# A change to a kernel

A Trainium2 kernel in raw Bass. Each change is traced through the code before it is run; then its result is given, and at the end why.

## The inputs

From the reference program:

~~~python
D_MODEL = 2048
BATCH = 1
SEQ = 256
DEPTH = 2
CHUNK = 64
N_META = 16
N_MIXERS = 2
N_S5_LAYERS = (DEPTH + 1) // 2
N_ATT_LAYERS = DEPTH // 2
EPS = 1e-6
S5_WIDTH = D_MODEL // 2
S5_GROUP = 16
S5_GROUPS = S5_WIDTH // S5_GROUP
S5_STATE = 64
DT_MIN = 1e-3
DT_MAX = 1e-1
HEAD_DIM = 64
N_HEADS = D_MODEL // HEAD_DIM
N_KV = N_HEADS // 8
GQA = N_HEADS // N_KV
Q_WIDTH = N_HEADS * HEAD_DIM
KV_WIDTH = N_KV * HEAD_DIM
WINDOW = 128
WINDOW_CHUNKS = WINDOW // CHUNK
REL_BUCKETS = 32
REL_MAX_DIST = 128
D_FF = 4 * D_MODEL
kernel_name = "hybrid_s5_swa_sink_streaming_trunk"
~~~

The reference program's inputs, by name, type and shape:

~~~text
x: float32 [1, 256, 2048]
meta_tokens: float32 [16, 2048]
norm_mix_gain: float32 [2, 2048]
norm_mlp_gain: float32 [2, 2048]
s5_w_in: float32 [1, 2048, 1024]
s5_log_dt: float32 [1, 64]
s5_a_re: float32 [1, 64, 64]
s5_a_im: float32 [1, 64, 64]
s5_b_re: float32 [1, 64, 64, 16]
s5_b_im: float32 [1, 64, 64, 16]
s5_c_re: float32 [1, 64, 16, 64]
s5_c_im: float32 [1, 64, 16, 64]
s5_d: float32 [1, 1024]
s5_w_glu: float32 [1, 1024, 1024]
s5_b_glu: float32 [1, 1024]
s5_w_out: float32 [1, 1024, 2048]
attn_w_qkv: float32 [1, 2048, 2560]
attn_q_gain: float32 [1, 64]
attn_k_gain: float32 [1, 64]
attn_sinks: float32 [1, 32]
attn_w_o: float32 [1, 2048, 2048]
rel_bias_table: float32 [32, 32]
mlp_w1: float32 [2, 2048, 8192]
mlp_w2: float32 [2, 8192, 2048]
~~~

## The kernel

This version passes the check below. Parts that the changes do not touch are left out, as marked.

~~~python
import math
from contextlib import ExitStack
import numpy as np
import concourse.bass as bass
from concourse import mybir
F32, F32R, I32 = mybir.dt.float32, mybir.dt.float32r, mybir.dt.int32
ACT, ALU, AX = mybir.ActivationFunctionType, mybir.AluOpType, mybir.AxisListType
D, NMETA, SEQ = 2048, 16, 256
L = NMETA + SEQ
KT = D // 128
EPS = 1e-6
WIDTH, GROUPS, GCH, STATE = D // 2, 64, 16, 64
CT = WIDTH // 128
PAIRS = GROUPS // 2
CHUNKS = L // 2
HD, NH, NKV = 64, 32, 4
CHUNK, NC = 64, SEQ // 64
HEADS = NH // NKV
KEYS = 2 * CHUNK + NMETA
RING = 4
N_IN = 16
H_GLU, H_OUT, H_MLP0 = 0, 8, 24
H_QKV = H_MLP0 + 256
H_WO = H_QKV + 40
H_MLP1 = H_WO + 32
H_END = H_MLP1 + 256
G_GLU, G_OUT, G_MLP0 = 0, 2, 6
G_QKV = G_MLP0 + 48
G_WO = G_QKV + 5
# ... lines 30 to 35 stand in the diff
MAGIC = 12582912.0
MAGIC12 = MAGIC / 4096
V_GAIN, V_D, V_BGLU, V_QG, V_KG, NVEC = 0, 64, 72, 80, 81, 82
REL0 = L - 1
NREL = REL0 + CHUNK
NEG = -1.0e30
def shape_constants():
    p = np.arange(128)
    c = np.zeros((128, 6, 128), np.float32)
    c[:, 0] = np.eye(128)
    c[:, 1] = 1.0
    c[:, 2] = (p[:, None] // 64 == p[None] // 64) / 64.0
    c[:, 3] = p[:, None] // 64 == (p[None] // 16) % 2
    c[:, 4] = p[:, None] // 32 == p[None] // 32
    c[:, 5, 0:17] = 8 * np.arange(17)
    c[:, 5, 17:25] = np.arange(8)
    c[:, 5, 32:40] = p[:, None] // 16 == np.arange(8)[None]
    rel = np.arange(NREL) - REL0
    n = np.abs(rel)
    far = np.log(np.maximum(n, 1).astype(np.float32) / np.float32(8)) / np.float32(math.log(16))
    far = np.minimum(8 + (far * np.float32(8)).astype(np.int32), 15)
    bucket = np.where(rel > 0, 16, 0) + np.where(n < 8, n, far)
    onehot = (np.arange(32)[:, None] == bucket[None]).astype(np.float32)
    return c.reshape(128, 768), np.ascontiguousarray(onehot)
def trunk(nc, x, meta, g_mix, g_mlp, w_in, log_dt, a_re, a_im, b_re, b_im, c_re, c_im, d_skip,
          w_glu, b_glu, w_out, w_qkv, q_gain, k_gain, sinks, w_o, rel_table, w1, w2,
          consts, onehot, out):
    ctx = ExitStack()
    sems = {}
    def sem(name):
        if name not in sems:
            sems[name] = ctx.enter_context(nc.semaphore(name))
        return sems[name]
    def sb(name, shape, dt=F32):
        return ctx.enter_context(nc.sbuf_tensor(name, shape, dt))
    def at(offset, name, shape, dt=F32):
        with ExitStack() as st:
            if offset:
                st.enter_context(nc.sbuf_tensor(f"below_{name}", [128, offset // 4], F32))
            return st.enter_context(nc.sbuf_tensor(name, shape, dt))
    BY_CHUNK = [[1, 2], [2, CHUNKS]]
    BOTH = [[0, 2], [1, 4 * CHUNKS]]
    def twice(table, i):
        return view(table[:, 4 * i:4 * i + 4, :], BOTH)
    def by_pair(t):
        if not isinstance(t, bass.AP):
            t = t[:, :, :]
        return t.rearrange("p k (a c) -> p k a c", a=4)
    def view(ap, dims):
        return bass.AP(ap.tensor, ap.offset, [list(ap.ap[0])] + [list(d) for d in dims])
    with ctx:
        h = sb("h", [128, KT, L])
        raw = sb("raw", [128, RING, 2, 512])
        cst = sb("cst", [128, 6, 128])
        vecs = sb("vecs", [128, NVEC])
        hbglu = sb("hbglu", [128, 8])
        sinkb = sb("sinkb", [128, NH])
        var = sb("var", [128, L])
        rs0 = sb("rs0", [128, L])
        rstd = sb("rstd", [128, L])
        acc = ctx.enter_context(nc.psum_tensor("acc", [128, 8, 512], F32))
        ident, ones, block64 = cst[:, 0, :], cst[:, 1, :], cst[:, 2, :]
        mask2, mask32 = cst[:, 3, :], cst[:, 4, :]
        steps, mask8 = cst[:, 5, 0:25], cst[:, 5, 32:40]
        HG, A0, AR, WS = 0, 34816, 52224, 139264
        whi = at(WS, "whi", [128, RING, 2, 512], F32R)
        wlo = at(WS + 16384, "wlo", [128, RING, 2, 512], F32R)
        hg_hi = at(HG, "hg_hi", [128, KT, L], F32R)
        hg_lo = at(HG + 17408, "hg_lo", [128, KT, L], F32R)
        a_hi = at(A0, "a_hi", [128, CT, L], F32R)
        a_lo = at(A0 + 8704, "a_lo", [128, CT, L], F32R)
        rbuf = at(AR, "rbuf", [128, 4, L])
        asq = at(AR + 4352, "asq", [128, 4, L])
        sqb = at(AR + 8704, "sqb", [128, 4, L])
        ssq = at(AR + 13056, "ssq", [128, 4, L])
        hg = at(HG, "hg", [128, KT, L])
        wb = at(HG + 17408, "wb", [128, CT, 2, 2, 128])
        gt = at(HG + 17408, "gt", [128, CT, 2, L], F32R)
        g_hi, g_lo = gt[:, :, 0, :], gt[:, :, 1, :]
        u = at(A0, "u", [128, CT, L])
# ... lines 116 to 124 left out
        tb = at(AR + 29440, "tb", [128, 2, CHUNKS])
# ... lines 126 to 180 left out
        s_raw = [sem(f"raw_landed{k}") for k in range(RING)]
        block = ctx.enter_context(nc.Block())
        def half(h0, i):
            return h0 if i is None else h0 + 32 * i
        def load_half(sp, h0, i, src):
            if h0 >= RING:
                sp.wait_ge(sem("lo_split"), half(h0 - RING + 1, i))
            else:
                sp.wait_ge(sem("in_used"), N_IN - RING + h0 + 1)
            sp.dma_start(raw[:, h0 % RING, :, :], src).then_inc(s_raw[h0 % RING], 16)
        def split_hi(act, h0, i=None):
            k = h0 % RING
            n = 16 * ((N_IN + h0) // RING + 1)
            act.wait_ge(s_raw[k], n if i is None else n + 16 * (32 // RING) * i)
            if h0 >= RING:
                act.wait_ge(sem("half_used"), half(h0 - RING + 1, i))
            nc.scalar.activation(whi[:, k, :, :], raw[:, k, :, :], ACT.Copy).then_inc(sem("hi_split"), 1)
        def split_lo(dve, h0, i=None):
            k = h0 % RING
            dve.wait_ge(sem("hi_split"), half(h0 + 1, i))
            nc.vector.tensor_tensor(wlo[:, k, :, :], raw[:, k, :, :], whi[:, k, :, :],
                                    ALU.subtract).then_inc(sem("lo_split"), 1)
        def mm_half(pe, h0, i, bset, xh, xl, kt, cols, first, last, packed=False):
            pe.wait_ge(sem("lo_split"), half(h0 + 1, i))
            k, n_tok = h0 % RING, cols.stop - cols.start
            for n in range(4):
                for t in range(2):
                    for j, (w, xx) in enumerate(((whi, xh), (whi, xl), (wlo, xh))):
                        o = acc[:, bset + n // 2, SEQ * (n % 2):SEQ * (n % 2 + 1)] if packed \
                            else acc[:, 4 * bset + n, 0:n_tok]
                        m = nc.tensor.matmul(o, w[:, k, t, 128 * n:128 * n + 128], xx[:, kt + t, cols],
                                             start=first and t == 0 and j == 0 and not (packed and n % 2),
                                             stop=last and t == 1 and j == 2, skip_group_check=packed)
            m.then_inc(sem("half_used"), 1)
        ALLT, REAL = slice(0, L), slice(NMETA, L)
        def mm_group(pe, h0, i, g0, gi, xh, xl, halves, cols, ready=None):
            if g0 >= 2:
                pe.wait_ge(sem("group_out"), g0 - 1 if gi is None else g0 - 1 + 6 * gi)
            for j in range(halves):
                if ready:
                    ready(j)
                mm_half(pe, h0 + j, i, g0 % 2, xh, xl, 2 * j, cols, j == 0, j == halves - 1)
# ... lines 223 to 231 left out
                                 ACT.Square).then_inc(sem("sq_ready"), 1)
        def norm_dve(dve, k, g, cols):
            dve.wait_ge(sem("hg_hi_ready"), 4 * (k - 1) + g + 1)
            for t in range(4 * g, 4 * g + 4):
                last = nc.vector.scalar_tensor_tensor(
                    out=gained[k][1][:, t, cols], in0=h[:, t, cols],
                    scalar=vecs[:, V_GAIN + 16 * k + t:V_GAIN + 16 * k + t + 1],
                    in1=gained[k][0][:, t, cols], op0=ALU.mult, op1=ALU.subtract)
            last.then_inc(sem("hg_ready"), 1)
            dve.wait_ge(sem("sq_ready"), 4 * (k - 1) + g + 1)
            nc.vector.tensor_reduce(out=ssq[:, g, cols], in_=sqb[:, :, cols].rearrange("p t n -> p n t"),
                                    axis=AX.X, op=ALU.add).then_inc(sem("ssq_ready"), 1)
        def norm_pe(pe, k, bank, cols):
            n = cols.stop - cols.start
            for g in range(4):
                pe.wait_ge(sem("ssq_ready"), 4 * (k - 1) + g + 1)
                m = nc.tensor.matmul(acc[:, bank, 0:n], ones, ssq[:, g, cols], start=g == 0, stop=g == 3)
            m.then_inc(sem("stat_ready"), 1)
        chain = [0]
        def link(ins):
            chain[0] += 1
            ins.then_inc(sem("dve_chain"), 1)
            nc.vector.wait_ge(sem("dve_chain"), chain[0])
        def newton(y, v, t):
            link(nc.vector.scalar_tensor_tensor(out=t, in0=v, scalar=-0.5, in1=y, op0=ALU.mult, op1=ALU.mult))
            link(nc.vector.tensor_tensor(t, t, y, ALU.mult))
            link(nc.vector.scalar_tensor_tensor(out=y, in0=t, scalar=1.5, in1=y, op0=ALU.add, op1=ALU.mult))
        def norm_rstd_dve(dve, k, cols):
            n = cols.stop - cols.start
            bank = STAT_BANK[k]
            dve.wait_ge(sem("stat_ready"), k + 1)
            nc.vector.tensor_scalar(var[:, cols], acc[:, bank, 0:n], 1.0 / D, EPS, ALU.mult,
                                    ALU.add).then_inc(sem("var_ready"), 1)
            dve.wait_ge(sem("rs0_ready"), k + 1)
            link(nc.vector.tensor_copy(rstd[:, cols], rs0[:, cols]))
            newton(rstd[:, cols], var[:, cols], rs0[:, cols])
        def norm_rstd_act(act, k, cols):
            act.wait_ge(sem("var_ready"), k + 1)
            nc.scalar.activation(rs0[:, cols], var[:, cols], ACT.Ln).then_inc(sem("ln_ready"), 1)
            act.wait_ge(sem("ln_ready"), k + 1)
            nc.scalar.activation(rs0[:, cols], rs0[:, cols], ACT.Exp, scale=-0.5).then_inc(sem("rs0_ready"), 1)
        STAT_BANK = [4, 4 * ((G_MLP0 + 1) % 2), 4 * ((G_QKV + 1) % 2), 4 * ((G_MLP1 + 1) % 2)]
        def mlp_pe(pe, H, G, layer, c, cols):
            h0, g0 = H + 32 * c, G + 6 * c
            atok = slice(0, cols.stop - cols.start)
            k = 1 + 2 * layer
            for g in range(2):
                def ready(j):
                    if c == 0 and g == 0 and j % 2 == 0:
                        pe.wait_ge(sem("hg_ready"), 4 * (k - 1) + j // 2 + 1)
                    if c == 0 and g == 0 and j == 6:
                        pe.wait_ge(sem("group_out"), g0)
                        norm_pe(pe, k, STAT_BANK[k], cols)
                if c == 0 and g == 1:
                    pe.wait_ge(sem("var_ready"), k + 1)
                mm_group(pe, h0 + 8 * g, None, g0 + g, None, *gained[k], 8, cols, ready)
            for g in range(4):
                def ready(j):
                    if g == 0 and j % 2 == 0:
                        pe.wait_ge(sem("a_ready"), 16 * layer + 2 * c + j // 2 + 1)
                mm_group(pe, h0 + 16 + 4 * g, None, g0 + 2 + g, None, a_hi, a_lo, 4, atok, ready)
        def mm_wide(pe, h0, bset, kt, first, last):
            pe.wait_ge(sem("lo_split"), h0 + 1)
            k = h0 % RING
            for n in range(4):
                for t in range(2):
                    cols = slice(128 * n, 128 * n + 128)
                    nc.tensor.matmul(acc[:, 4 * bset + n, :], whi[:, k, t, cols], hg3[:, :, kt + t, REAL],
                                     start=first and t == 0, stop=False, skip_group_check=True)
                    m = nc.tensor.matmul(acc[:, 4 * bset + n, 0:SEQ], wlo[:, k, t, cols], hg3_hi[:, kt + t, REAL],
                                         start=False, stop=last and t == 1, skip_group_check=True)
            m.then_inc(sem("half_used"), 1)
        def mlp1_pe(pe, c):
            h0, g0 = H_MLP1 + 32 * c, G_MLP1 + 6 * c
            for g in range(2):
                def ready(j):
                    if c == 0 and g == 0 and j % 2 == 0:
                        pe.wait_ge(sem("hg_ready"), 8 + j // 2 + 1)
                    if c == 0 and g == 0 and j == 6:
                        pe.wait_ge(sem("group_out"), g0)
# ... lines 312 to 343 stand in the diff
            k = 1 + 2 * layer
            def a_count(m):
                return 16 * layer + 2 * c + m if i is None else 16 * layer + m + 2 * i
            def low(g):
                dve.wait_ge(sem("a_hi_ready"), a_count(g + 1))
# ... lines 349 to 355 stand in the diff
                    dve.wait_ge(sem("half_used"), half(h0 + j + 1, i))
                    src = acc[:, 4 * ((g0 + ends) % 2):4 * ((g0 + ends) % 2) + 4, 0:n]
                    if ends < 2:
                        if layer or ends or i is not None or c:
                            dve.wait_ge(sem("a_sq_ready"), a_count(ends))
                        if layer:
                            dve.wait_ge(sem("low_part"), a_count(ends) - 15)
                            nc.vector.tensor_tensor(rbuf[:, :, 0:n], rbuf[:, :, 0:n], src,
                                                    ALU.add).then_inc(sem("both_parts"), 1)
                            dve.wait_ge(sem("both_parts"), a_count(ends) - 15)
                            src = rbuf[:, :, 0:n]
                        nc.vector.scalar_tensor_tensor(
                            out=rbuf[:, :, 0:n], in0=src, scalar=0.0,
                            in1=view(rstd[:, cols], [[0, 4], [1, n]]),
                            op0=ALU.max, op1=ALU.mult).then_inc(sem("group_out"), 1)
                    else:
# ... lines 372 to 378 stand in the diff
                        if layer and i is None and c == 0:
                            nc.vector.tensor_copy(dst, src).then_inc(sem("group_out"), 1)
                        else:
                            nc.vector.tensor_tensor(dst, dst, src, ALU.add).then_inc(sem("group_out"), 1)
                if h0 + j + RING < H_END:
                    split_lo(dve, h0 + j + RING, i)
                if ends in (0, 1):
                    low(ends)
                if last_chunk and ends is not None and ends >= 2 and layer == 0:
                    norm_dve(dve, 2, ends - 2, ALLT)
        def bias_load(eng, k):
            bd = bias_dram
            if k < 2:
                eng.dma_start(bias_w[64 * k:64 * k + 64, :, :],
                              bass.AP(bd.tensor, REL0 - 2 * CHUNK + 1,
                                      [[1, 64], [NREL, NH], [1, 128]])).then_inc(sem("bias_landed"), 16)
            else:
                pr, par = (k - 2) // 2, k % 2
                first = REL0 - NMETA - CHUNK * (2 * pr + par + 1) + 1
                eng.dma_start(bias_m[64 * par:64 * par + 64, pr, :, :],
                              bass.AP(bd.tensor, first, [[1, 64], [NREL, NH], [1, NMETA]])).then_inc(sem("bias_landed"), 16)
        def mlp_act(act, H, G, layer, c, i, cols, last_chunk):
# ... lines 401 to 407 stand in the diff
                    split_hi(act, h0 + j + RING, i)
                if layer == 0 and c == 0 and i is None and j in BIAS_AFTER:
                    if j == BIAS_AFTER[0]:
                        act.wait_ge(sem("bias_stored"), 16)
                        act.wait_ge(sem("g_ready"), CT)
                    bias_load(act, BIAS_AFTER.index(j))
                if ends in (0, 1):
                    cnt = 16 * layer + ends + (2 * c if i is None else 2 * i)
                    if layer:
                        low = 4 * ((g0 + ends) % 2)
                        act.wait_ge(sem("half_used"), half(h0 + j + 1, i))
                        act.wait_ge(sem("a_sq_ready"), cnt)
                        nc.scalar.activation(rbuf[:, :, 0:n], acc[:, low:low + 4, n:2 * n],
                                             ACT.Copy).then_inc(sem("low_part"), 1)
                    act.wait_ge(sem("group_out"), g0 + ends + 1 if i is None else g0 + ends + 1 + 6 * i)
                    if layer or c or ends or i is not None:
                        act.wait_ge(sem("a_ready"), cnt)
                    nc.scalar.activation(asq[:, :, 0:n], rbuf[:, :, 0:n], ACT.Square).then_inc(sem("a_sq_ready"), 1)
                    act.wait_ge(sem("a_sq_ready"), cnt + 1)
                    nc.scalar.activation(a_hi[:, 4 * ends:4 * ends + 4, 0:n], asq[:, :, 0:n],
                                         ACT.Copy).then_inc(sem("a_hi_ready"), 1)
                if last_chunk and ends is not None and ends >= 2 and layer == 0:
                    norm_act(act, 2, ends - 2, ALLT, (sem("group_out"), g0 + ends + 1))
        SIN_FULL = 6.283185
        (ARE, AIM, LDT, DT, LRE, LIM, MAG, F1, SH, SN, BRE, NBIM, BIM, FRE, NFIM, FIM, AR2, NAI2, AI2, MAGT, FH, FL,
         T0, T1, T2, T3, T4) = range(27)
        ANGLE_PART = [slice(0, 8), slice(8, PAIRS)]
        def P(k):
            return prm[:, k, :]
        def raw_in(k):
            return raw[:, k, :, :].rearrange("p t (a n) -> p (t a) n", a=2)
        @block.sync
        def _(sp):
            for b in range(4):
                for tb in range(2):
                    sp.dma_start(xs[:, tb, 512 * b:512 * b + 512],
                                 x[0, 128 * tb:128 * tb + 128, 512 * b:512 * b + 512]).then_inc(sem(f"x_landed{b}"), 16)
                if b == 0:
                    sp.dma_start(ms[:, :], meta).then_inc(sem("ms_landed"), 16)
            for part, b in enumerate((b_re, b_im)):
                sp.dma_start(braw[:, part, :], b[0].rearrange("(q g) p c -> q (g p c)", g=2)).then_inc(sem("b_landed"), 16)
            for g in range(4):
                for j in range(4):
                    k = 4 * g + j
                    if k >= RING:
                        sp.wait_ge(sem("in_used"), k - RING + 1)
                    src = w_in[0][512 * j:512 * j + 512, 256 * g:256 * g + 256]
                    sp.dma_start(raw_in(k % RING), src.rearrange("(t p) n -> p t n", p=128)).then_inc(s_raw[k % RING], 16)
            def stream(h0, w, n_groups, halves, col0=0):
                for g in range(n_groups):
                    for j in range(halves):
                        src = w[256 * j:256 * j + 256, col0 + 512 * g:col0 + 512 * g + 512]
                        load_half(sp, h0 + halves * g + j, None, src.rearrange("(t p) n -> p t n", p=128))
            def stream_mlp(H, layer):
                with sp.Fori(0, 8) as c:
                    for g in range(2):
# ... lines 464 to 473 stand in the diff
            stream(H_QKV, w_qkv[0], 1, 8, D)
            stream(H_QKV + 8, w_qkv[0], 4, 8)
            for k, (g, j) in enumerate(WO_ORDER):
                src = w_o[0, 256 * j:256 * j + 256, 512 * g:512 * g + 512]
                load_half(sp, H_WO + k, None, src.rearrange("(t p) n -> p t n", p=128))
            stream_mlp(H_MLP1, 1)
            for g in range(4):
                sp.wait_ge(sem("group_out"), G_MLP1 + 44 + g + 1)
                sp.dma_start(out[0].rearrange("(b p) n -> p b n", p=128)[:, :, 512 * g:512 * g + 512],
                             out_rows[:, :, 512 * g:512 * g + 512]).then_inc(sem("out_landed"), 16)
            sp.wait_ge(sem("out_landed"), 4 * 16)
        @block.tensor
        def _(pe):
            tr = nc.tensor.transpose
            pe.wait_ge(sem("cst_landed"), 16)
            pe.wait_ge(sem("gain_landed"), 16)
            tr(acc[:, 5, 0:KT], vrow[0:KT, :], ident[0:KT, 0:KT]).then_inc(sem("gain_tr"), 1)
            pe.wait_ge(sem("dt_spread"), 1)
            for k in range(3):
                m = tr(acc[:, 4, PAIRS * k:PAIRS * (k + 1)], prow[:, k, :], ident[0:PAIRS, 0:PAIRS])
            m.then_inc(sem("par_tr"), 1)
            def x_unit(n):
                if n == 0:
                    pe.wait_ge(sem("ms_landed"), 16)
                if n % 2 == 0:
                    pe.wait_ge(sem(f"x_landed{n // 2}"), 32)
                if n >= 2:
                    pe.wait_ge(sem("x_out"), n - 1)
                for t in range(2):
                    k, bank = 2 * n + t, 2 * (n % 2) + t
                    tr(acc[:, bank, 0:NMETA], ms[:, 128 * k:128 * k + 128], ident[0:NMETA, 0:NMETA])
                    for tb in range(2):
                        m = tr(acc[:, bank, NMETA + 128 * tb:NMETA + 128 * tb + 128],
                               xs[:, tb, 128 * k:128 * k + 128], ident)
                m.then_inc(sem("x_tr"), 1)
            for n in range(6):
                x_unit(n)
            pe.wait_ge(sem("b_landed"), 32)
            pe.wait_ge(sem("par_out"), 1)
            for part in range(2):
                if part:
                    pe.wait_ge(sem("gain_out"), 1)
                for c in range(GCH):
                    m = tr(acc[:, 4 + part, PAIRS * c:PAIRS * (c + 1)], braw[:, part, c::GCH],
                           ident[0:PAIRS, 0:PAIRS])
                m.then_inc(sem("b_tr"), 1)
            x_unit(6)
            x_unit(7)
            for part in range(2):
                pe.wait_ge(sem(f"c_landed{part}"), 16 * 8)
                pe.wait_ge(sem("bt_out"), part + 1)
                for t in range(4):
                    m = tr(acc[:, 4 + part, 128 * t:128 * t + 128], craw[:, part, t, :], ident)
                m.then_inc(sem("c_tr"), 1)
            IN_BANK = [6, 0, 6, 6]
            def in_half(g, j):
                k = 4 * g + j
                if g == 0:
                    pe.wait_ge(sem("hg0_ready"), 2 * j + 2)
                if g == 1 and j == 0:
                    pe.wait_ge(sem("x_out"), 8)
                if g >= 2 and j == 0:
                    pe.wait_ge(sem("u_out"), 1 if g == 2 else 3)
                pe.wait_ge(s_raw[k % RING], 16 * (k // RING + 1))
                for n in range(2):
                    for t in range(4):
                        m = nc.tensor.matmul(acc[:, IN_BANK[g] + n, 0:L], raw_in(k % RING)[:, t, 128 * n:128 * n + 128],
                                             hg[:, 4 * j + t, :], start=j == 0 and t == 0, stop=j == 3 and t == 3)
                m.then_inc(sem("in_used"), 1)
            in_half(0, 0)
            in_half(0, 1)
            pe.wait_ge(sem("dssq_ready"), 1)
            pe.wait_ge(sem("cc_out"), 1)
            for tb in range(2):
                nc.tensor.matmul(acc[:, 4, NMETA + 128 * tb:NMETA + 128 * tb + 128], ones, dssq[:, tb, :],
                                 start=True, stop=True, skip_group_check=True)
            nc.tensor.matmul(acc[:, 4, 0:NMETA], ones[0:NMETA, :], dssq[0:NMETA, 2, 0:NMETA], start=True, stop=True,
                             skip_group_check=True).then_inc(sem("stat_ready"), 1)
            in_half(0, 2)
            in_half(0, 3)
# ... lines 554 to 580 left out
            def responses():
                pe.wait_ge(sem("wb_ready"), 4)
                pe.wait_ge(sem("dg_ready"), 1)
                for power in range(2):
                    for i in range(CT):
                        o = acc[:, 4 + power, 64 * i:64 * i + 64]
                        if power == 0:
                            nc.tensor.matmul(o, ident, dg[:, i, :], start=i == 0, stop=False, skip_group_check=True)
                        for part in range(2):
                            m = nc.tensor.matmul(o, bp[:, power, part, 128 * i:128 * i + 128],
                                                 cc[:, part, 4 * i:4 * i + 4, :],
                                                 start=power == 1 and part == 0 and i == 0, stop=part == 1,
                                                 skip_group_check=True)
                m.then_inc(sem("kd_tr"), 1)
            def s5_in(i):
# ... lines 596 to 600 left out
                for part in range(2):
                    for r in range(2):
                        for a in range(4):
                            rows = slice(32 * a, 32 * a + 32)
                            m = nc.tensor.matmul(acc[:, a, CHUNKS * part:CHUNKS * (part + 1)],
                                                 wb[rows, i, 1 - r, part, :], u[rows, i, r::2],
                                                 start=part == 0 and r == 0, stop=r == 1,
                                                 skip_group_check=True)
                m.then_inc(sem("v_ready"), 1)
            def s5_out(i):
                bank = 4 + i % 2
# ... lines 612 to 615 left out
                for r, power, s in ((0, 0, 0), (1, 1, 0), (1, 0, 1)):
                    nc.tensor.matmul(acc[:, bank, CHUNKS * r:CHUNKS * (r + 1)], kd[:, power, i, :],
                                     u[:, i, s::2], start=r == 0, stop=False, skip_group_check=True)
# ... lines 619 to 622 left out
                for r in range(2):
                    for part, zz, k in ((0, zc, 0), (1, zc, 1), (1, zs, 0), (0, zs, 1)):
                        for a in range(4):
                            m = nc.tensor.matmul(
                                acc[32 * a:32 * a + 32, bank, CHUNKS * r + 1:CHUNKS * (r + 1)],
                                ca[:, r, part, i, 32 * a:32 * a + 32], zz[i % 2][:, k, CHUNKS * a:CHUNKS * (a + 1) - 1],
                                start=False, stop=zz is zs and k == 1, skip_group_check=True)
# ... lines 630 to 648 left out
            for g in range(4):
# ... lines 650 to 652 left out
                mm_group(pe, H_OUT + 4 * g, None, G_OUT + g, None, a_hi, a_lo, 4, ALLT, ready)
            for c in range(8):
                mlp_pe(pe, H_MLP0, G_MLP0, 0, c, ALLT)
            def kv_stats():
                pe.wait_ge(sem("group_out"), G_QKV + 1)
# ... lines 658 to 666 left out
            def q_stat(n):
# ... lines 668 to 670 left out
                for pr in range(2):
                    for t in range(4):
                        m = nc.tensor.matmul(acc[:, 7, 8 * pr + 2 * t:8 * pr + 2 * t + 2],
                                             qsq[:, t, 128 * pr:128 * pr + 128], block64[:, 0::64],
                                             start=True, stop=True, skip_group_check=True)
                m.then_inc(sem("q_stat"), 1)
            def scores(s):
# ... lines 678 to 682 left out
                for t in range(4):
                    nc.tensor.matmul(acc[:, 6, 32 * t:32 * t + 32], qn[:, t, 128 * pr:128 * pr + 128],
                                     kk[:, n, :, 0:NMETA], start=True, stop=True, skip_group_check=True)
                for t in range(4):
                    for cp in range(2):
                        c = 2 * pr + cp
                        m = nc.tensor.matmul(acc[64 * cp:64 * cp + 64, 4 + t // 2, 256 * (t % 2):256 * (t % 2) + 256],
                                             qn[:, t, CHUNK * c:CHUNK * c + CHUNK],
                                             kk[:, n, :, NMETA + CHUNK * c:NMETA + CHUNK * c + 128],
                                             start=True, stop=True, skip_group_check=True)
# ... lines 693 to 704 left out
            def values(s):
# ... lines 706 to 709 left out
                for par in range(2):
                    rows = slice(64 * par, 64 * par + 64)
                    for cp in range(2):
                        o = acc[rows, 7, :].rearrange("p (t c q) -> p t c q", t=4, c=2)[:, :, cp, :]
                        nc.tensor.matmul(o, vw[:, 2 * pr + cp, n, :],
                                         ptw[:, par::2, CHUNK * cp:CHUNK * cp + CHUNK],
                                         start=cp == 0, stop=False, skip_group_check=True)
                    for t in range(4):
                        m = nc.tensor.matmul(acc[rows, 7, 128 * t:128 * t + 128], vm[:, n, 2 * t + par, :],
                                             ptm[:, :], start=False, stop=True, skip_group_check=True)
# ... lines 720 to 734 left out
            for g in range(5):
# ... lines 736 to 739 left out
                if g >= 1:
                    pe.wait_ge(sem("group_out"), G_QKV + g)
                if g == 2:
                    pe.wait_ge(sem("kv_read"), 1)
                def ready(j):
                    if g == 0 and j % 2 == 0:
                        pe.wait_ge(sem("hg_ready"), 4 + j // 2 + 1)
                    if g == 0 and j == 6:
                        pe.wait_ge(sem("group_out"), G_QKV)
# ... lines 749 to 760 left out
            for k, (g, j) in enumerate(WO_ORDER):
                if j == 0:
                    if g == 0:
                        pe.wait_ge(sem("group_out"), G_WO)
                    if g == 1:
                        pe.wait_ge(sem("s_read"), 8)
                    if g == 2:
                        pe.wait_ge(sem("group_out"), G_WO + 1)
                if g == 0 and j % 2 == 0:
                    pe.wait_ge(sem("o_ready"), j // 2 + 1)
                mm_half(pe, H_WO + k, None, WO_BANK[g], o_hi, o_lo, 2 * j, slice(0, SEQ), j == 0, j == 7, True)
# ... lines 772 to 776 left out
        def _(act):
# ... lines 778 to 793 left out
            def turns(src, dst_half, dst_full, ready, done):
                act.wait_ge(sem(ready), 1)
                nc.scalar.activation(dst_full, src, ACT.Sin, scale=SIN_FULL)
                nc.scalar.activation(dst_half, src, ACT.Sin, scale=SIN_FULL / 2).then_inc(sem(done), 1)
            def spread(dst, src, ready, n, done):
                act.wait_ge(sem(ready), n)
                for part in range(2):
                    for g in range(2):
                        ps = slice(64 * g, 64 * g + 64)
                        op = nc.scalar.activation(dst[ps, part, :].rearrange("p (q g c) -> p q g c", g=2, c=GCH)[:, :, g, :],
                                                  src[ps, part, :, :], ACT.Copy)
# ... lines 805 to 866 left out
            for i in range(CT):
                act.wait_ge(sem("y_ready"), i + 1)
                nc.scalar.activation(tb[:, :, :], y_of(i), ACT.Square, scale=math.sqrt(0.044715)).then_inc(sem("ysq_ready"), 1)
                act.wait_ge(sem("t_made"), i + 1)
                nc.scalar.activation(thb[:, :, :], tb[:, :, :], ACT.Tanh, scale=math.sqrt(2 / math.pi)).then_inc(sem("th_ready"), 1)
# ... lines 872 to 878 left out
            for j in range(8):
                split_hi(act, H_GLU + j + RING)
                if j % 4 == 3:
                    g = j // 4
                    act.wait_ge(sem("half_used"), H_GLU + j + 1)
# ... lines 884 to 889 left out
                    act.wait_ge(sem("group_out"), G_GLU + g + 1)
                    nc.scalar.activation(a_hi[:, 4 * g:4 * g + 4, :], rbuf[:, :, :], ACT.Copy,
                                         scale=0.5).then_inc(sem("z_hi_ready"), 1)
            for j in range(16):
                split_hi(act, H_OUT + j + RING)
                if j % 4 == 3:
                    norm_act(act, 1, j // 4, ALLT, (sem("group_out"), G_OUT + j // 4 + 1))
# ... lines 897 to 905 left out
            def q_squares(n):
                act.wait_ge(sem("group_out"), G_QKV + 2 + n)
# ... lines 908 to 931 left out
            def out_hi(n):
                act.wait_ge(sem("o_out"), 2 * n + 2)
                if n == 0:
                    act.wait_ge(sem("half_used"), H_WO)
# ... lines 936 to 948 left out
            for j in range(40):
# ... lines 950 to 955 left out
                split_hi(act, H_QKV + j + RING)
                g = j // 8
                if j == 7:
                    act.wait_ge(sem("group_out"), G_QKV + 1)
# ... lines 960 to 969 left out
            for j in range(32):
                split_hi(act, H_WO + j + RING)
# ... lines 972 to 976 left out
                if j in WO_ENDS:
                    norm_act(act, 3, WO_ENDS[j], REAL, (sem("group_out"), G_WO + WO_ENDS[j] + 1))
# ... lines 979 to 983 left out
        def _(pool):
# ... lines 985 to 990 left out
            rows = [(V_GAIN + 16 * k, (g_mix, g_mlp)[k % 2][k // 2].rearrange("(a b) -> a b", b=128)) for k in (1, 2, 3)]
            rows += [(V_D, d_skip[0].rearrange("(a b) -> a b", b=128)),
                     (V_BGLU, b_glu[0].rearrange("(a b) -> a b", b=128))]
            for part, c in enumerate((c_re, c_im)):
                for t in range(4):
                    for g in range(2):
                        src = c[0].rearrange("(t q g) c p -> t g q c p", t=4, g=2)[t, g]
                        pool.dma_start(craw[:, part, t, 64 * g:64 * g + 64], src).then_inc(sem(f"c_landed{part}"), 16)
            for r0, src in rows:
                pool.dma_start(vrow[r0:r0 + src.shape[0], :], src).then_inc(sem("vec_landed"), 16)
# ... lines 1001 to 1005 left out
            pool.dma_start(sinkb[:, :], bass.AP(sinks.tensor, sinks.offset, [[0, 128], [1, NH]])).then_inc(sem("sink_landed"), 16)
# ... lines 1007 to 1044 left out
        def _(dve):
# ... lines 1046 to 1053 left out
            def exp_exact(dst, src):
                x_, k_, r_, q_ = P(T0), P(T1), P(T2), P(T3)
                link(ts(x_, src, -87.0, 88.0, ALU.max, ALU.min))
# ... lines 1057 to 1068 left out
            def to_nearest(dst, src, magic=MAGIC):
                link(ts(dst, src, magic, magic, ALU.add, ALU.subtract))
# ... lines 1071 to 1119 left out
            def scale(dst, src, re, im, sign, done):
# ... lines 1121 to 1123 left out
                tt(dst[:, :, :, :], src[:, :, :, :], f_re, ALU.mult)
                link(tt(btmp[:, :, :, :], src[:, ::-1, :, :], f_im, ALU.mult))
# ... lines 1126 to 1213 left out
            def s5_cubic(i):
                dve.wait_ge(sem("ysq_ready"), i + 1)
                stt(out=tb[:, :, :], in0=tb[:, :, :], scalar=1.0, in1=y_of(i), op0=ALU.add,
# ... lines 1217 to 1249 left out
            for j in range(8):
                split_lo(dve, H_GLU + j + RING)
                if j % 4 == 3:
# ... lines 1253 to 1258 left out
                    stt(out=rbuf[:, :, :], in0=rbuf[:, :, :], scalar=1.0, in1=asq[:, :, :],
                        op0=ALU.add, op1=ALU.mult).then_inc(sem("group_out"), 1)
                    dve.wait_ge(sem("z_hi_ready"), g + 1)
                    stt(out=a_lo[:, 4 * g:4 * g + 4, :], in0=rbuf[:, :, :], scalar=0.5,
                        in1=a_hi[:, 4 * g:4 * g + 4, :], op0=ALU.mult, op1=ALU.subtract).then_inc(sem("z_ready"), 1)
            def residual(G, g, cols):
                n = cols.stop - cols.start
                dst = h[:, 4 * g:4 * g + 4, cols]
                tt(dst, dst, acc[:, 4 * ((G + g) % 2):4 * ((G + g) % 2) + 4, 0:n], ALU.add).then_inc(sem("group_out"), 1)
            for j in range(16):
                if j % 4 == 3:
                    dve.wait_ge(sem("half_used"), H_OUT + j + 1)
                    residual(G_OUT, j // 4, ALLT)
                split_lo(dve, H_OUT + j + RING)
# ... lines 1273 to 1319 left out
            def out_low(n):
                dve.wait_ge(sem("o_hi_ready"), n + 1)
                rows = (slice(None), slice(4 * n, 4 * n + 4))
                tt(o_lo[rows], o_sb[rows], o_hi[rows], ALU.subtract).then_inc(sem("o_ready"), 1)
# ... lines 1324 to 1335 left out
            for j in range(40):
# ... lines 1337 to 1339 left out
                if j % 8 == 7:
                    dve.wait_ge(sem("half_used"), H_QKV + j + 1)
                    b = 4 * ((G_QKV + g) % 2)
                    if g == 0:
                        tt(kvb[:, :, :], acc[:, b:b + 4, 0:L], view(rstd[:, :], [[0, 4], [1, L]]),
                           ALU.mult).then_inc(sem("group_out"), 1)
                        dve.wait_ge(sem("group_out"), G_QKV + 1)
# ... lines 1347 to 1351 left out
                    else:
                        if g > 1:
                            dve.wait_ge(sem("s_ready"), 2 * g - 2)
                        tt(qn[:, :, :].rearrange("p t (c q) -> p (t c) q", q=CHUNK)[:, :, ::-1],
                           acc[:, 0:2, :].rearrange("p b (c q) -> p (b c) q", q=CHUNK),
                           view(rstd[:, REAL], [[0, 4], [1, SEQ]]), ALU.mult).then_inc(sem("group_out"), 1)
                    if g == 4:
                        out_low(0)
                split_lo(dve, H_QKV + j + RING)
# ... lines 1361 to 1369 left out
                if j == 10:
                    dve.wait_ge(sem("k_root"), 1)
                    newton(ky[:, :, :], kv_[:, :, :], ksq[:, :, :])
                    for n in range(NKV):
                        ps = slice(64 * (n % 2), 64 * (n % 2) + 64)
                        for dst, src in ((slice(0, NMETA), slice(0, NMETA)), (slice(NMETA + CHUNK, None), slice(NMETA, L))):
                            op = stt(out=kk[ps, n, n % 2, dst], in0=kvb[ps, n // 2, src], scalar=vecs[ps, V_KG:V_KG + 1],
                                     in1=ky[ps, n // 2, src], op0=ALU.mult, op1=ALU.mult)
# ... lines 1378 to 1382 left out
            for j in range(32):
                if j in WO_ENDS:
                    g = WO_ENDS[j]
                    dve.wait_ge(sem("half_used"), H_WO + j + 1)
                    dst = h[:, 4 * g:4 * g + 4, REAL]
                    tt(dst, dst, acc[:, WO_BANK[g]:WO_BANK[g] + 2, :].rearrange("p b (t n) -> p (b t) n", t=2),
                       ALU.add).then_inc(sem("group_out"), 1)
                split_lo(dve, H_WO + j + RING)
# ... lines 1391 to 1417 left out
~~~

## The check

Each version is built for the chip and then run in the instruction-level simulator with its race detector on. The run must end, and the outputs must be finite and agree with the reference within bounds. A version can fail by a data race, a semaphore race, a deadlock, NaN or inf, wrong values, a read of memory that it has not written, or a refusal by the build. The simulator fills memory that was never written with NaN and refuses most reads of bytes that still belong to an earlier tile. The race detector takes semaphore waits and drains, with what follows from them, as order. Queue order serves between TensorE's matmuls and transposes, except in the row-tile case below; on another engine it does not order a compute instruction's write after an earlier compute instruction's read, whatever the distance. It also counts as data races, when nothing orders them, two engines on one PSUM bank and 32-partition quadrant, reads included; two matmuls from different row tiles of one tiling mode into one bank and quadrant; and two Pool instructions in which different Q7 cores both read or both write the same 16 partitions, the cores being counted from each operand's start partition. A wait on an engine's compute instruction covers its earlier compute instructions. Most reads of SBUF or PSUM bytes last written under another tensor's name are refused, padding included.

## Change 1, to the kernel above

~~~diff
--- before.py
+++ after.py
@@ -30,6 +30,10 @@
 G_MLP1 = G_WO + 4
 WO_ORDER = [(g, j) for g in (0, 1) for j in range(6)] + [(g, j) for g in (0, 1) for j in (6, 7)] \
     + [(g, j) for g in (2, 3) for j in range(8)]
+W2_ORDER = [(0, 0), (0, 1), (1, 0), (1, 1), (0, 2), (0, 3), (1, 2), (1, 3)] + [(g, j) for g in (2, 3) for j in range(4)]
+W2_BANK = [4, 6, 0, 2]
+ENDS = ({7: 0, 15: 1, 19: 2, 23: 3, 27: 4, 31: 5},
+        {7: 0, 15: 1, **{16 + k: 2 + g for k, (g, j) in enumerate(W2_ORDER) if j == 3}})
 WO_ENDS = {WO_ORDER.index((g, 7)): g for g in range(4)}
 WO_BANK = [0, 4, 0, 2]
 BIAS_AFTER = (9, 12, 17, 20, 24, 28)
@@ -312,32 +316,32 @@
                         norm_pe(pe, 3, STAT_BANK[3], REAL)
                 if c == 0 and g == 1:
                     pe.wait_ge(sem("var_ready"), 4)
-                pe.wait_ge(sem("group_out"), g0 + g - 1)
+                pe.wait_ge(sem("group_out"), g0 + (2 * g - 2 if c else g - 1))
                 for j in range(8):
                     ready(j)
                     mm_wide(pe, h0 + 8 * g + j, (g0 + g) % 2, 2 * j, j == 0, j == 7)
-            for g in range(4):
-                bank = 4 * ((g0 + 2 + g) % 2)
-                pe.wait_ge(sem("group_out"), g0 + 1 + g)
-                if c == 0:
+            for kk_, (g, j) in enumerate(W2_ORDER):
+                bank = W2_BANK[g]
+                if j == 0:
+                    pe.wait_ge(sem("group_out"), g0 + 1 + g // 2)
+                if j == 0 and c == 0:
                     for tb in range(2):
                         for t in range(4):
                             nc.tensor.matmul(acc[:, bank + tb, 128 * t:128 * t + 128],
                                              h[:, 4 * g + t, NMETA + 128 * tb:NMETA + 128 * tb + 128], ident,
                                              start=t == 0, stop=False, skip_group_check=True)
-                for j in range(4):
-                    if g == 0 and j % 2 == 0:
-                        pe.wait_ge(sem("a_ready"), 16 + 2 * c + j // 2 + 1)
-                    pe.wait_ge(sem("lo_split"), h0 + 16 + 4 * g + j + 1)
-                    k = (h0 + 16 + 4 * g + j) % RING
-                    for t in range(2):
-                        for tb in range(2):
-                            rows = slice(128 * tb, 128 * tb + 128)
-                            for n, (xx, w) in enumerate(((a_hi, whi), (a_lo, whi), (a_hi, wlo))):
-                                m = nc.tensor.matmul(acc[:, bank + tb, :], xx[:, 2 * j + t, rows], w[:, k, t, :],
-                                                     start=c > 0 and j == 0 and t == 0 and n == 0,
-                                                     stop=j == 3 and t == 1 and n == 2, skip_group_check=True)
-                    m.then_inc(sem("half_used"), 1)
+                if g == 0 and j % 2 == 0:
+                    pe.wait_ge(sem("a_ready"), 16 + 2 * c + j // 2 + 1)
+                pe.wait_ge(sem("lo_split"), h0 + 16 + kk_ + 1)
+                k = (h0 + 16 + kk_) % RING
+                for t in range(2):
+                    for tb in range(2):
+                        rows = slice(128 * tb, 128 * tb + 128)
+                        for n, (xx, w) in enumerate(((a_hi, whi), (a_lo, whi), (a_hi, wlo))):
+                            m = nc.tensor.matmul(acc[:, bank + tb, :], xx[:, 2 * j + t, rows], w[:, k, t, :],
+                                                 start=c > 0 and j == 0 and t == 0 and n == 0,
+                                                 stop=j == 3 and t == 1 and n == 2, skip_group_check=True)
+                m.then_inc(sem("half_used"), 1)
         def mlp_dve(dve, H, G, layer, c, i, cols, last_chunk):
             h0, g0 = (H + 32 * c, G + 6 * c) if i is None else (H, G)
             n = cols.stop - cols.start
@@ -349,7 +353,7 @@
                 nc.vector.tensor_tensor(a_lo[:, 4 * g:4 * g + 4, 0:n], asq[:, :, 0:n],
                                         a_hi[:, 4 * g:4 * g + 4, 0:n], ALU.subtract).then_inc(sem("a_ready"), 1)
             for j in range(32):
-                ends = {7: 0, 15: 1, 19: 2, 23: 3, 27: 4, 31: 5}.get(j)
+                ends = ENDS[layer].get(j)
                 if ends is not None:
                     if ends == 0 and i is None and c == 0:
                         norm_rstd_dve(dve, k, cols)
@@ -372,7 +376,7 @@
                         g = ends - 2
                         dve.wait_ge(sem("group_out"), g0 + ends - 5 if i is None else g0 + ends - 5 + 6 * i)
                         if layer:
-                            src = acc[:, 4 * ((g0 + ends) % 2):4 * ((g0 + ends) % 2) + 2, :]
+                            src = acc[:, W2_BANK[g]:W2_BANK[g] + 2, :]
                             dst = out_rows[:, :, 512 * g:512 * g + 512]
                         else:
                             dst = h[:, 4 * g:4 * g + 4, cols]
@@ -401,7 +405,7 @@
             h0, g0 = (H + 32 * c, G + 6 * c) if i is None else (H, G)
             n = cols.stop - cols.start
             for j in range(32):
-                ends = {7: 0, 15: 1, 19: 2, 23: 3, 27: 4, 31: 5}.get(j)
+                ends = ENDS[layer].get(j)
                 if ends == 0 and i is None and c == 0:
                     norm_rstd_act(act, 1 + 2 * layer, cols)
                 if h0 + j + RING < H_END:
@@ -464,10 +468,9 @@
                         for j in range(8):
                             src = w1[layer, 256 * j:256 * j + 256, bass.ds(c * 1024 + 512 * g, 512)]
                             load_half(sp, H + 8 * g + j, c, src.rearrange("(t p) n -> p t n", p=128))
-                    for g in range(4):
-                        for j in range(4):
-                            src = w2[layer, bass.ds(c * 1024 + 256 * j, 256), 512 * g:512 * g + 512]
-                            load_half(sp, H + 16 + 4 * g + j, c, src.rearrange("(t p) n -> p t n", p=128))
+                    for k, (g, j) in enumerate(W2_ORDER if layer else [(g, j) for g in range(4) for j in range(4)]):
+                        src = w2[layer, bass.ds(c * 1024 + 256 * j, 256), 512 * g:512 * g + 512]
+                        load_half(sp, H + 16 + k, c, src.rearrange("(t p) n -> p t n", p=128))
             stream(H_GLU, w_glu[0], 2, 4)
             stream(H_OUT, w_out[0], 4, 4)
             stream_mlp(H_MLP0, 0)
~~~

### Trace

1. The diff, in order.
 - Constants: W2_ORDER (16 pairs), W2_BANK = [4, 6, 0, 2], and ENDS, one dict per layer.
 - mlp1_pe, first product: the `group_out` wait becomes g0 + 2g - 2 for c > 0.
 - mlp1_pe, second product: one loop over W2_ORDER, with new banks, `group_out` waits only at j == 0, and seeding from h at c == 0.
 - mlp_dve: `ends` from ENDS[layer]; the source bank comes from W2_BANK.
 - mlp_act: `ends` from ENDS[layer].
 - stream_mlp: w2 load order follows W2_ORDER when layer is 1.

2. Constants by hand. H_MLP0 = 24, H_QKV = 280, H_WO = 320, H_MLP1 = 352, H_END = 608; G_MLP0 = 6, G_QKV = 54, G_WO = 59, G_MLP1 = 63. W2_ORDER has (0,3) at 5, (1,3) at 7, (2,3) at 11 and (3,3) at 15. ENDS[1] is therefore {7:0, 15:1, 21:2, 23:3, 27:4, 31:5}, and ENDS[0] equals the old dict. Every key lies in range(32), and the ends still occur in the order 0 to 5, so `group_out` still rises by six per chunk.

3. First product, banks. g0 = 63 + 6c is odd for every c, so g = 0 uses bset 1 (banks 4-7) and g = 1 uses bset 0 (banks 0-3). Is the new wait late enough for g = 0, c > 0? At c = 1, g0 = 69 and the wait is 67 = 63 + 4, which counts ends 0, 1, 2 and 3 of chunk 0. Ends 2 and 3 read W2_BANK 4-5 and 6-7, exactly the banks about to be overwritten. For g = 1 the wait is 69, all six, which covers ends 4 and 5 on banks 0-3. At c = 7, g0 = 105, and the waits are 103 and 105. At c = 0 the waits stay 62 and 63. WO_BANK puts group 1 in 4-5 and group 3 in 2-3: 62 covers groups 0 to 2 and 63 covers group 3. STAT_BANK[3] is bank 0, whose use already waits for 63 and whose reader is covered by `var_ready` at 4.

4. Second product, bank entry. The wait is g0 + 1 + g // 2. At c = 0 that is 64, 64, 65, 65. Output groups 0 and 1 enter banks 4-7 after 64, the increment of end 0. Does ScalarE still read the upper columns of 4-7 then? `nc.scalar.activation(rbuf..., acc[:, low:low + 4, n:2 * n]...)` increments `low_part`, and VectorE waits for it before its add, then for `both_parts`, then increments `group_out`. Both readers precede 64. Groups 2 and 3 enter banks 0-3 after 65, which covers end 1 likewise.

5. Interleaved accumulation. Banks 4-5 (group 0) and 6-7 (group 1) are open at once. Could one group's start clear the other's bits? The PSUM page of the Trainium skill says a starting matmul clears only its own 2 KiB bank in the quadrants written. The groups occupy different banks, so neither touches the other. Within a bank at c = 0, the seed has start at t == 0 only; the other three 128-column pieces find clear bits and overwrite, then the products have start False (`c > 0` false) and accumulate. At c > 0, the start is at j == 0, t == 0, n == 0, once for each tb, over all 512 columns. Group 1's j == 0 is kk_ = 2 and its seed sits directly before it, reading h tiles 4 to 7. h was final at `group_out` 63, already waited for.

6. Are the a operands ready for group 1? kk_ 2 and 3 are j = 0, 1 and read tiles 0 to 3, covered by group 0's wait at j = 0 (16 + 2c + 1). kk_ = 4 is (0,2) and waits for 16 + 2c + 2 before tiles 4 and 5; (1,2) and (1,3) follow it. Groups 2 and 3 come later still. The overwrite of a_hi in the next chunk waits for that chunk's end 0, which needs its first eight halves, issued after all W2 matmuls. The TensorE page has matmuls finish in program order, so `half_used` covers those reads.

7. Weights and loads. Position k loads w2 rows c*1024 + 256j and columns 512g into half H + 16 + k. PE at kk_ waits `lo_split` for h0 + 16 + kk_ + 1 and uses slot (h0 + 16 + kk_) % 4. At kk_ = 2, c = 0 that is half 370, slot 2, holding (1,0), and the matmul uses j = 0 and bank 6. At kk_ = 15 it is half 383, slot 3, (3,3). One increment of `half_used` follows each half, so the total stays 32 per chunk. Layer 0 keeps its former nested order.

8. Evacuation. At j = 21 VectorE waits `half_used` h0 + 22, meaning kk_ 0 to 5 are complete, including (0,3). It reads banks 4-5 while PE may write 6-7 or 0-3: distinct banks. At j = 23 it waits h0 + 24, after (1,3), and reads 6-7. At 27 and 31 it reads 0-1 and 2-3 after h0 + 28 and h0 + 32. PE in the next chunk is then on 4-7, and ScalarE's next end-0 read is also 4-7, disjoint from 0-3. ScalarE's end-1 read of 0-3 needs the next g = 1 product, which waited for all six ends.

9. out_rows. For end 2 the wait is g0 - 3, which is the previous chunk's same-column write: (g0 - 6) + 3. For end 5 it is g0, (g0 - 6) + 6. Each read-modify-write is ordered. Final stores wait 107 + g + 1, and end g + 2 of c = 7 gives 105 + g + 3 = 108 + g; these agree. The placement of out_rows is in left-out lines; its first writes move from h0 + 20 to h0 + 22, later than formerly, and its other ends keep their j.

10. Deadlock. At j = 21 VectorE has already split through half h0 + 24, and PE needs only h0 + 21 for (0,3). PE at kk_ = 8 needs end 1, done at j = 15. In the next chunk PE's g = 0 wait needs end 3 at j = 23, with `half_used` h0 + 24 already issued. The g = 1 wait needs end 5, which needs all W2 halves, all before it on PE. Its eight g = 0 halves need splits VectorE makes after j = 27 to 31 and 0 to 3, and those need no g = 1 work. No cycle appears.

11. ScalarE's hunk only uses ends 0 and 1 in layer 1, at unchanged j; `norm_act` is for layer 0 only. Shapes are unchanged: acc[:, 6:8, :] is [128, 2, 512], matching out_rows[:, :, 512g:...].

12. Forecast. No fault emerged. The riskiest new access is the next chunk's first product into banks 4-7 while output groups 2 and 3 are still being evacuated; `pe.wait_ge(sem("group_out"), g0 + (2 * g - 2 if c else g - 1))` closes it, since that value counts both readers of 4-7. The version is expected to pass.

Verdict before the run: it passes the check (chance of passing: 95 in 100).

### Result

The version passed the check. It also gave the right result on a Trainium2 chip.

## Why change 1 passed

A near version failed with a data race:

~~~text
PsumBankConflict: PSUM bank conflict (core 0): Activation READ(acc) and the earlier PE WRITE(acc) both use PSUM bank 0, partitions 0-31, and nothing orders them: the earlier instruction is PE instruction #9740 and engine Activation is only synchronized with PE instructions through #9729.
Prior Instruction I-11235 :  PE Matmult out=[dt.float32@acc_set:[[4096, 128], [1, 512]]] in=[dt.float32r@wlo_set:[[4096, 128], [1, 512]], dt.float32r@a_hi_set:[[2176, 128], [1, 128]]] start_tensor_calc=False stop_tensor_calc=False tile_size=(128, 128) tile_position=(0, 0) 
[cut]
~~~

From that version to this one:

~~~diff
--- before.py
+++ after.py
@@ -32,4 +32,5 @@
     + [(g, j) for g in (2, 3) for j in range(8)]
 W2_ORDER = [(0, 0), (0, 1), (1, 0), (1, 1), (0, 2), (0, 3), (1, 2), (1, 3)] + [(g, j) for g in (2, 3) for j in range(4)]
+W2_BANK = [4, 6, 0, 2]
 ENDS = ({7: 0, 15: 1, 19: 2, 23: 3, 27: 4, 31: 5},
         {7: 0, 15: 1, **{16 + k: 2 + g for k, (g, j) in enumerate(W2_ORDER) if j == 3}})
@@ -316,10 +317,10 @@
                 if c == 0 and g == 1:
                     pe.wait_ge(sem("var_ready"), 4)
-                pe.wait_ge(sem("group_out"), g0 + (g if c else g - 1))
+                pe.wait_ge(sem("group_out"), g0 + (2 * g - 2 if c else g - 1))
                 for j in range(8):
                     ready(j)
                     mm_wide(pe, h0 + 8 * g + j, (g0 + g) % 2, 2 * j, j == 0, j == 7)
             for kk_, (g, j) in enumerate(W2_ORDER):
-                bank = 2 * g
+                bank = W2_BANK[g]
                 if j == 0:
                     pe.wait_ge(sem("group_out"), g0 + 1 + g // 2)
@@ -376,5 +377,5 @@
                         dve.wait_ge(sem("group_out"), g0 + ends - 5 if i is None else g0 + ends - 5 + 6 * i)
                         if layer:
-                            src = acc[:, 2 * g:2 * g + 2, :]
+                            src = acc[:, W2_BANK[g]:W2_BANK[g] + 2, :]
                             dst = out_rows[:, :, 512 * g:512 * g + 512]
                         else:
~~~

The tightest place is the moment the second product enters PSUM. TensorE starts w2 groups 0 and 1 after `group_out` reaches g0 + 1, which is end 0 only. G_MLP1 = 63, so g0 = 63 + 6c is always odd. End 0 therefore reads banks 4-7, and end 1 still has to read banks 0-3: ScalarE the columns n:2n, VectorE the columns 0:n.

`W2_BANK = [4, 6, 0, 2]` puts groups 0 and 1 in the four banks already read. Groups 2 and 3 enter banks 0-3 after g0 + 2, once end 1 is done. ScalarE's read is included, because VectorE waits on `low_part` before it raises `group_out`.

The near version had `bank = 2 * g`, so group 0 wrote banks 0-1 after g0 + 1. Its message shows Activation reading `acc` in bank 0 against a PE matmul on `wlo` and `a_hi`, with Activation synchronized only through #9729 and not #9740. The matmul with 512 columns of `wlo` and 128 of `a_hi` is the second product's, and the reader is end 1's copy into `rbuf`, whose `half_used` wait ends with the first product. The conflict rule, reads included, comes from the message and the PSUM page.

With the new banks, the next chunk's g = 0 product reuses banks 4-7, and its wait g0 - 2 covers ends 0 to 3. The g = 1 product waits for all six.

The trace in hindsight. The forecast was right. Step 4 decided it: it counts both readers of each bank set before the w2 groups enter, which is the order the near version lacked. Steps 3 and 8 close the next chunk's reuse.

Step 10 is false in one detail: the g = 0 halves need "splits VectorE makes after j = 27 to 31". The split at j = 27 makes half h0 + 31, the last w2 half. The next chunk's halves 0 to 3 come from j = 28 to 31, and halves 4 to 7 from j = 0 to 3. The absence of a cycle still stands.

Step 12 called the next chunk's reuse of banks 4-7 the riskiest access; the near run broke at bank 0, at the second product's entry, which step 4 had closed. The pass settles the placement of `out_rows`, which step 9 left to unprinted lines.

To carry over. When accumulation groups move to other PSUM banks, match each bank's first new write with the wait before it, and check that this wait counts every earlier reader of that bank, ScalarE's partial reads included.
